# A change to a kernel

A Trainium2 kernel in Tile. Each change is traced through the code before it is run; then its result is given, and at the end why.

## The inputs

From the reference program:

~~~python
D_MODEL = 1024
BATCH = 1
SEQ = 256
DEPTH = 1
HG_HEADS = 8
HG_DK = 128
HG_DV = 128
HG_WIDTH = HG_HEADS * HG_DK
HG_VWIDTH = HG_HEADS * HG_DV
HG_CHUNK = 64
NORM_EPS = 1e-5
RW_HEAD = 64
RW_HEADS = D_MODEL // RW_HEAD
RW_WIDTH = RW_HEADS * RW_HEAD
DECAY_LORA = 64
AAA_LORA = 64
MV_LORA = 32
GATE_LORA = 128
RW_LN_EPS = 64e-5
RW_SPLITS = (RW_WIDTH, RW_WIDTH, RW_WIDTH, DECAY_LORA, DECAY_LORA, AAA_LORA, GATE_LORA)
RW_COLS = 3 * RW_WIDTH + 2 * DECAY_LORA + AAA_LORA + GATE_LORA
IN_SPLITS = (HG_WIDTH, HG_WIDTH, HG_WIDTH, HG_VWIDTH, HG_VWIDTH, RW_COLS, D_MODEL, D_MODEL)
IN_COLS = 3 * HG_WIDTH + 2 * HG_VWIDTH + RW_COLS + 2 * D_MODEL
N_EXPERTS = 32
TOP_K = 4
D_EXPERT = D_MODEL
SWIGLU_ALPHA = 1.702
SWIGLU_LIMIT = 7.0
MOE_BLOCK = 256
DN_ALPHA = (2 * DEPTH) ** 0.25
DN_BETA = (8 * DEPTH) ** -0.25
kernel_name = 'hgrn2_rwkv7_gated_moe_deepnorm_encoder'
~~~

The reference program's inputs, by name, type and shape:

~~~text
x: float32 [1, 256, 1024]
w_in: float32 [1, 1024, 10560]
hg_lb_logits: float32 [1, 1024]
hg_norm_w: float32 [1, 128]
rw_mu: float32 [1, 3392]
rw_w0: float32 [1, 2, 1024]
rw_w_up: float32 [1, 2, 64, 1024]
rw_a0: float32 [1, 1024]
rw_a_up: float32 [1, 64, 1024]
rw_g_up: float32 [1, 128, 1024]
rw_k_k: float32 [1, 1024]
rw_k_a: float32 [1, 1024]
rw_r_k: float32 [1, 16, 64]
rw_lnx_w: float32 [1, 1024]
rw_lnx_b: float32 [1, 1024]
rw_v_down: float32 [0, 1024, 32]
rw_v_up: float32 [0, 32, 1024]
rw_v0: float32 [0, 1024]
proj_a: float32 [1, 1024, 1024]
proj_b: float32 [1, 1024, 1024]
w_out: float32 [1, 1024, 1024]
ln1_g: float32 [1, 1024]
ln1_b: float32 [1, 1024]
router_w: float32 [1, 1024, 32]
router_b: float32 [1, 32]
moe_w1: float32 [1, 32, 1024, 2048]
moe_b1: float32 [1, 32, 2048]
moe_w2: float32 [1, 32, 1024, 1024]
moe_b2: float32 [1, 32, 1024]
ln2_g: float32 [1, 1024]
ln2_b: float32 [1, 1024]
~~~

## The kernel

This version passes the check below. Parts that the changes do not touch are left out, as marked.

~~~python
import math
from contextlib import ExitStack
import concourse.bass as bass
import concourse.tile as tile
from concourse import mybir
from concourse._compat import with_exitstack
F32 = mybir.dt.float32
F32R = mybir.dt.float32r
BF16 = mybir.dt.bfloat16
I32 = mybir.dt.int32
AF = mybir.ActivationFunctionType
OP = mybir.AluOpType
PSUM = bass.MemoryType.PSUM
P = 128
S = 256
D = 1024
KT = 8
KAPPA = math.exp(-0.5)
ALPHA = 2.0 ** 0.25
NE = 32
C_HQ, C_FF, C_FB, C_HI, C_OG = 0, 1024, 2048, 3072, 4096
C_RW = 5120
C_LORA = C_RW + 3072
C_GA, C_GB = 8512, 9536
STEPS = 8
QUARTER = 90.0
NW = 3
RB = 3
LA = 3
NG = 4
def rb(h):
    return 64 * (1 - h)
def qb(h, d):
    return rb(h) + (32 if d == 0 else 0)
def qk(h, d):
    return rb(h) + (0 if d == 0 else 32)
@with_exitstack
def tile_encoder(ctx: ExitStack, tc: tile.TileContext, A, out):
    nc = tc.nc
    V, SC, G, T = nc.vector, nc.scalar, nc.gpsimd, nc.tensor
    const = ctx.enter_context(tc.tile_pool(name="const", bufs=1))
    jp = const.tile([P, P], I32, name="jp")
    G.iota(jp, pattern=[[1, P]], base=0, channel_multiplier=-1)
    ident = const.tile([P, P], F32, name="ident")
    V.tensor_scalar(ident, jp, 0.0, None, op0=OP.is_equal)
    tri = const.tile([P, P], F32, name="tri")
    V.tensor_scalar(tri, jp, 0.0, None, op0=OP.is_gt)
    ones = const.tile([P, P], F32, name="ones")
    V.memset(ones, 1.0)
    w_in = A["w_in"][0]
    def rsqrt(pool, src, n, scale, eps, floor=False):
        s = pool.tile([P, n], F32, name="nw_s")
        if floor:
            V.tensor_scalar(s, src, eps, None, op0=OP.max)
        else:
            V.tensor_scalar(s, src, scale, eps, op0=OP.mult, op1=OP.add)
        y = pool.tile([P, n], F32, name="nw_y")
        t = pool.tile([P, n], F32, name="nw_t")
        V.tensor_scalar(y.bitcast(I32), s.bitcast(I32), 1, None, op0=OP.logical_shift_right)
        V.tensor_scalar(y.bitcast(I32), y.bitcast(I32), -1, 0x5F3759DF, op0=OP.mult, op1=OP.add)
        for _ in range(3):
            V.tensor_tensor(out=t, in0=s, in1=y, op=OP.mult)
            V.scalar_tensor_tensor(out=t, in0=t, scalar=-0.5, in1=y, op0=OP.mult, op1=OP.mult)
            V.scalar_tensor_tensor(out=y, in0=t, scalar=1.5, in1=y, op0=OP.add, op1=OP.mult)
        return y
    front = ExitStack()
    ps = front.enter_context(tc.tile_pool(name="ps", bufs=3, space=PSUM))
    fc = front.enter_context(tc.tile_pool(name="fc", bufs=1))
    def bank(tag, bufs=None):
        return ps.tile([P, 512], F32, name="bank_" + tag, tag=tag, bufs=bufs)
    bd, bs, bc, bh, by = (lambda t=t, n=n: bank(t, n) for t, n in (("d", 3), ("p", 1), ("c", 2), ("h", 1), ("y", 1)))
    def cp(eng, out, in_):
        if eng is SC:
            SC.activation(out, in_, AF.Copy)
        else:
            eng.tensor_copy(out, in_)
    late = ctx.enter_context(tc.tile_pool(name="late", bufs=1, side="right"))
    X = late.tile([P, KT, S], F32, name="xT0", tag="r", bufs=4)
    obT = late.tile([P, KT, S], F32, name="obT", tag="r", bufs=4)
    oaT = late.tile([P, KT, S], F32, name="oaT", tag="r", bufs=4)
    ring = front.enter_context(tc.tile_pool(name="ring", bufs=3))
    def split(hi, lo, src, eng):
        SC.activation(hi, src, AF.Copy)
        eng.tensor_tensor(out=lo, in0=src, in1=hi.bitcast(F32), op=OP.subtract)
    hlp = [None]
    recent = [None]
    def run_all(gen):
        try:
            while True:
                next(gen)
        except StopIteration as s:
            return s.value
    def dense(*args, **kw):
        return run_all(dense_parts(*args, **kw))
    def dense_parts(w, c0, mov, tok=False, tiles=(0, 1)):
        b = bd()
        pair = isinstance(mov, tuple)
        n, last = 0, (3 if pair else 1) * KT * len(tiles) - 1
        for kh in range(2):
            wt = ring.tile([P, 4, 256], F32, name="wt")
            recent[0] = nc.sync.dma_start(out=wt, in_=w[512 * kh:512 * kh + 512, c0:c0 + 256].rearrange("(k p) n -> p k n", p=P))
            for kq in range(2):
                wq = wt[:, 2 * kq:2 * kq + 2, :]
                if pair:
                    wh = hlp[0].tile([P, 2, 256], F32R, name="wh")
                    wl = hlp[0].tile([P, 2, 256], F32R, name="wl")
                    split(wh, wl, wq, V)
                    terms = ((wh, mov[0]), (wl, mov[0]), (wh, mov[1]))
                else:
                    terms = ((wq, mov),)
                for k in range(2):
                    kk = 4 * kh + 2 * kq + k
                    for hh in tiles:
                        c = slice(hh * P, hh * P + P)
                        o = b[:, hh * 256:hh * 256 + 256]
                        for ws, xs_ in terms:
                            lhsT, rhs = (xs_[:, kk, c], ws[:, k, :]) if tok else (ws[:, k, c], xs_[:, kk, :])
                            T.matmul(o, lhsT=lhsT, rhs=rhs, start=n == 0, stop=n == last)
                            n += 1
                yield 1.3
        return b
    ld = tc.alloc_tile_pool(name="ld", bufs=1)
    x_tok = ld.tile([P, 2, D], F32, name="x_tok")
# ... lines 124 to 126 left out
    prm = ld.tile([P, P], F32, name="prm")
# ... lines 128 to 134 left out
    n = 0
    for name, src, cnt in rows:
        row[name] = n
        if len(src.shape) == 2 and name == "w0":
            src = src.rearrange("a (t p) -> (a t) p", p=P)
        elif name == "rk":
            src = src.rearrange("(t a) k -> t (a k)", a=2)
        else:
            src = src.rearrange("(t p) -> t p", p=P)
        nc.scalar.dma_start(out=prm[n:n + cnt, :], in_=src)
        n += cnt
    for k in range(0, KT, 2):
        b = bd()
        for kk in range(2):
# ... lines 149 to 154 left out
    T.transpose(out=b[:, :nrow], in_=prm[:nrow, :], identity=ident[:nrow, :nrow])
    pv = fc.tile([P, nrow], F32, name="pv")
    V.tensor_copy(pv, b[:, :nrow])
    hm = fc.tile([P, nrow], F32, name="hm")
    V.tensor_scalar(hm, pv, 0.5, None, op0=OP.mult)
    om = fc.tile([P, nrow], F32, name="om")
# ... lines 161 to 163 left out
    id64 = fc.tile([P, 64], F32, name="id64")
    V.tensor_tensor(out=id64, in0=ident[:, 0:64], in1=ident[:, 64:128], op=OP.add)
    blk = fc.tile([P, P], F32, name="blk")
# ... lines 167 to 169 left out
    jm = ld.tile([P, 32], F32, name="jm")
# ... lines 171 to 173 left out
    smask = fc.tile([P, 2, 64], F32, name="smask")
# ... lines 175 to 178 left out
    umask = fc.tile([P, 4], I32, name="umask")
# ... lines 180 to 183 left out
    half = fc.tile([P, 2], F32, name="half")
    m16 = fc.tile([P, 32], F32, name="m16")
    V.memset(m16, 0.0)
    pi = fc.tile([P, 1], I32, name="pi")
    G.iota(pi, pattern=[[0, 1]], base=0, channel_multiplier=1)
    V.tensor_scalar(pi, pi, 16, None, op0=OP.bitwise_and)
# ... lines 190 to 195 left out
    reset = fc.tile([P, S], F32, name="reset")
    V.memset(reset, 1.0)
    V.memset(reset[:, 0:S:32], 0.0)
    ii = ld.tile([P, 2, 32], I32, name="ii")
    G.iota(ii[:, 0, :], pattern=[[0, 32]], base=0, channel_multiplier=1)
    G.iota(ii[:, 1, :], pattern=[[1, 32]], base=0, channel_multiplier=0)
    xo = ld.tile([P, 32], I32, name="xo")
    V.tensor_tensor(out=xo, in0=ii[:, 0, :], in1=ii[:, 1, :], op=OP.bitwise_xor)
    V.tensor_scalar(xo, xo, 31, None, op0=OP.bitwise_and)
    lmask = fc.tile([P, 6, 32], I32, name="lmask")
    V.tensor_scalar(lmask[:, 0, :], xo, 0, None, op0=OP.is_equal)
    xs = ld.tile([P, 32], I32, name="xs")
    for l in range(5):
        V.tensor_scalar(xs, xo, l, None, op0=OP.logical_shift_right)
        V.tensor_scalar(lmask[:, l + 1, :], xs, 1, None, op0=OP.is_equal)
    gb1 = late.tile([P, 16], F32, name="gb1")
    V.tensor_copy(gb1, pv[:, row["g1"]:row["g1"] + 16])
    rwt = late.tile([P, KT, NE], F32, name="rwt")
    nc.scalar.dma_start(out=rwt, in_=A["router_w"][0].rearrange("(k p) e -> p k e", p=P))
    rbt = late.tile([P, NE], F32, name="rbt")
    rsrc = A["router_b"][0]
    nc.scalar.dma_start(out=rbt, in_=bass.AP(tensor=rsrc.tensor, offset=rsrc.offset, ap=[[0, P], [1, NE]]))
    def col(t, name, j=0):
        return t[:, row[name] + j:row[name] + j + 1]
    hl = pv[:, row["hl"]:row["hl"] + 8]
    sm = fc.tile([P, 4, 8], F32, name="sm")
    V.tensor_tensor(out=sm[:, 0], in0=hl, in1=hl, op=OP.subtract)
    SC.activation(sm[:, 1], sm[:, 0], AF.Exp)
    V.reciprocal(sm[:, 0], sm[:, 1])
    V.tensor_tensor(out=sm[:, 2], in0=sm[:, 0], in1=sm[:, 1], op=OP.mult)
    lbt = fc.tile([P, 2, 8], F32, name="lbt")
    V.tensor_tensor(out=lbt[:, 0], in0=sm[:, 2], in1=sm[:, 2], op=OP.subtract)
    V.tensor_scalar(lbt[:, 1], lbt[:, 0], -0.5, 0.5, op0=OP.mult, op1=OP.add)
    V.tensor_tensor(out=lbt[:, 0], in0=lbt[:, 0], in1=lbt[:, 1], op=OP.add)
    ld.release()
    bias = late.tile([P, 4, 768], BF16, name="bias")
    sel = late.tile([P, 32], BF16, name="sel")
    V.tensor_tensor(out=sel, in0=ident[:, 0:32], in1=ident[:, 64:96], op=OP.add)
    V.tensor_tensor(out=sel, in0=sel, in1=ident[:, 96:128], op=OP.add)
    def split_biases(tmp, g):
        bg = bias[:, g]
        fg = tmp.tile([P, 2, STEPS, 2, 32], F32, name="BK").rearrange("p d i s t -> p (d i s t)")[:, :768]
        for c0, src in ((0, A["moe_b1"][0]), (512, A["moe_b2"][0])):
            n = src.shape[1] // 4
            with tc.issue_after(recent[0].ins):
                nc.scalar.dma_start(out=fg[:, c0:c0 + n], in_=bass.AP(tensor=src.tensor, offset=src.offset + 32 * g * n,
                                                                      ap=[[0, 4], [n, 32], [1, n]]))
        SC.activation(bg, fg, AF.Copy)
        V.tensor_tensor(out=fg, in0=fg, in1=bg, op=OP.subtract)
        SC.activation(bg[64:128], fg[64:128], AF.Copy)
        V.tensor_tensor(out=bg[96:128], in0=fg[96:128], in1=bg[96:128], op=OP.subtract)
    sh = front.enter_context(tc.tile_pool(name="sh", bufs=1))
    pads = [fc.tile([P, S + 2], F32, name=f"pad{i}") for i in range(2)]
# ... lines 249 to 251 left out
    def shift(dst, src, name, j=0, n=P):
        pad = pads[npad[0] % 2]
        npad[0] += 1
        cp(SC, pad[:n, 1:S + 1], src)
        t1 = sh.tile([P, S], F32, name="sh_t")
        SC.activation(t1[:n], src, AF.Copy, scale=col(om, name, j)[:n])
        s = sh.tile([P, S], F32, name="sh_s")
        V.tensor_tensor(out=s[:n], in0=pad[:n, 0:S], in1=pad[:n, 2:S + 2], op=OP.add)
        V.scalar_tensor_tensor(out=dst, in0=s[:n], scalar=col(hm, name, j)[:n], in1=t1[:n],
                               op0=OP.mult, op1=OP.add)
    def sigmoid(dst, src, bias=None):
        SC.activation(dst, src, AF.Tanh, scale=0.5, **({} if bias is None else dict(bias=bias)))
        V.tensor_scalar(dst, dst, 0.5, 0.5, op0=OP.mult, op1=OP.add)
    lora = fc.tile([P, 3, S], F32, name="lora")
# ... lines 266 to 274 left out
    def dense_stream(rw, tmp, hp):
# ... lines 276 to 284 left out
        for t_ in ("A", "B"):
            g = late.tile([P, 2, 512], F32, name="gate2", tag=t_)
# ... lines 287 to 289 left out
        for n, t_ in enumerate(("kt", "k0", "sq", "sg")):
            yield from gate_part(C_GA + 256 * n, [tmp.tile([P, 512], F32, name="gate", tag=t_)])
            split_biases(tmp, n)
        done.add("gates")
    def prepare_stream(rw, tmp):
        for c in range(4):
            yield ("at", c * QUARTER + 15)
            yield ("need", f"run{c - 2}")
            yield ("need", f"k{c}")
            yield from rwkv_prepare(c, rw, tmp)
    def mix_stream(hp):
        for c in range(4):
            yield ("at", c * QUARTER + 50)
            yield ("need", f"in{c}")
            yield from hgrn_mix(c, hp)
            done.add(f"mix{c}")
        hp.release()
        pools["s"] = ctx.enter_context(tc.tile_pool(name="ringS", bufs=1, side="right")), 2
        done.add("ring")
    def run_stream(rw, W):
        for c in range(4):
            yield ("at", c * QUARTER + 70)
            yield ("need", f"inv{c}")
            yield from rwkv_run(c, rw, W)
            done.add(f"run{c}")
# ... lines 315 to 337 left out
    def rwkv_columns(qi, rw, tmp):
        kt = tmp.tile([P, 2, S], F32, name="kt")
        AS = late.tile([P, 2, 2, S], F32, name="AS", tag="A")
        vT = rw.tile([P, 2, S], F32, name="vT")
        box[f"col{qi}"] = kt, AS, vT
        def column(i, dst):
            b = yield from dense_parts(w_in, C_RW + 1024 * i + 256 * qi, X)
            for r in range(2):
                shift(dst[:, r], b[:, r * S:(r + 1) * S], "mu", 8 * i + 2 * qi + r)
            done.add("krv"[(1, 0, 2).index(i)] + str(qi))
        for i in (1, 0, 2):
            yield from column(i, (AS[:, :, 1], kt, vT)[i])
    def rwkv_prepare(qi, rw, tmp):
        kt, AS, vT = box[f"col{qi}"]
        L = [late.tile([P, 2, 16, 64], F32, name="L", tag="l", bufs=4) for _ in range(2)]
        Y = rw.tile([P, 16, 32], F32, name="Y", bufs=2)
        bon = rw.tile([P, 2, S], F32, name="bon", bufs=2)
        BS = rw.tile([P, 2, STEPS - 1, 2, 64], F32, name="BS", bufs=2)
        scl = rw.tile([P, 2, 2, STEPS - 1], F32, name="scl", bufs=2)
        vt = rw.tile([P, 2, 2, P], F32, name="vt", bufs=2)
        box[f"prep{qi}"] = L, Y, vt, bon, BS, scl
        cq = slice(256 * qi, 256 * qi + 256)
        wup = tmp.tile([P, 256], F32, name="wup")
        nc.scalar.dma_start(out=wup, in_=A["rw_w_up"][0].rearrange("a l n -> (a l) n")[:, cq])
        aup = tmp.tile([64, 256], F32, name="aup")
        nc.scalar.dma_start(out=aup, in_=A["rw_a_up"][0][:, cq])
        KB = late.tile([P, 2, 2, S], F32, name="KB", tag="B")
        k0 = tmp.tile([P, 2, S], F32, name="k0")
        sq = tmp.tile([P, 2, S], F32, name="sq")
# ... lines 367 to 384 left out
        V.tensor_tensor(out=AS[:, :, 0], in0=k0, in1=b.rearrange("p (r s) -> p r s", r=2), op=OP.mult)
        sqb = tmp.tile([P, 2, S], F32, name="sqb", tag="sq")
# ... lines 387 to 394 left out
        def pair(r):
# ... lines 396 to 398 left out
            sg = tmp.tile([P, 2, S], F32, name="sg", tag="sg")
# ... lines 400 to 406 left out
            at = tmp.tile([P, S], F32, name="at")
# ... lines 408 to 422 left out
            ee = late.tile([P, 2048], F32, name="ee", tag="e")
# ... lines 424 to 427 left out
            E = ee[:, 0:1024].rearrange("p (a s) -> p a s", a=4)
# ... lines 429 to 434 left out
            hc = tmp.tile([P, 2, 7], F32, name="hc")
# ... lines 436 to 440 left out
            EXB = ee[:, 1024:1536].rearrange("p (a s) -> p a s", a=2)
# ... lines 442 to 446 left out
            BK = tmp.tile([P, 2, STEPS, 2, 32], F32, name="BK")
# ... lines 448 to 481 left out
        def inverse():
            ee = late.tile([P, 2048], F32, name="ee", tag="e")
            Q = ee[:, 0:512].rearrange("p (n t) -> p n t", n=16)
            N = tmp.tile([P, 16, 16], F32, name="N", tag="k0")
            R = tmp.tile([P, 64], F32, name="R")
            RS = tmp.tile([P, 16, 32], F32, name="RS", tag="sg")
            def blocks(ap, q, d):
                v = ap.rearrange("p n (u t) -> p t u n", u=2)
                return v if d == 0 else v[:, ::-1, ::-1, :]
# ... lines 491 to 512 left out
            XB = ee[:, 512:1024].rearrange("p (n t) -> p n t", n=16)
# ... lines 514 to 540 left out
    def rwkv_run(qi, rw, W):
        L, Y, vt, bon, BS, scl = box[f"prep{qi}"]
        gup = rw.tile([P, 256], F32, name="gup")
# ... lines 544 to 549 left out
        def values(i):
            for d in range(2):
                c = 7 - i if d else i
                for h in range(2):
                    cp(SC, W[qk(h, d):qk(h, d) + 32, i % NW, :, 2 * h + d, :],
                       vt[32 * (c % 4):32 * (c % 4) + 32, c // 4, :, 64 * h:64 * h + 64])
        def outputs(i):
            for r in range(2):
                for h in range(2):
                    for d in range(2):
                        c = 7 - i if d else i
                        T.matmul(yv[32 * (c % 4):32 * (c % 4) + 32, c // 4, r, h, :], lhsT=L[h][:, d, 8 * r + i, 32:64],
                                 rhs=W[:, i % NW, r, 2 * h + d, :], start=c % 4 not in begun, stop=i >= 6 and r + h == 2)
                        begun.add(c % 4)
        def step_operand(i):
            Zi = rw.tile([P, 2, 2, 2, 64], F32, name="Z", bufs=3)
# ... lines 566 to 581 left out
        def chain():
# ... lines 583 to 588 left out
            for i in range(STEPS):
# ... lines 590 to 601 left out
                g = rw.tile([P, 2, 64], F32, name="gs")
# ... lines 603 to 630 left out
        def finish():
            st = rw.tile([P, 8, 6], F32, name="gn_st")
            mv = rw.tile([P, 8, 2], F32, name="gn_mv")
# ... lines 634 to 636 left out
            for n in range(8):
                V.bn_aggr(mv[:, n, :], st[:, n, :])
            yield 1
            rs = rsqrt(rw, mv[:, :, 1], 8, 1.0, 64e-5)
            yn = rw.tile([P, 4, P], F32, name="yn", tag="Z", bufs=3)
            ynv = yn.rearrange("p a (h v) -> p (a h) v", h=2)
            for n in range(8):
                V.tensor_scalar(ynv[:, n, :], yg[:, n, :], mv[:, n, 0:1], rs[:, n:n + 1],
                                op0=OP.subtract, op1=OP.mult)
            yield 2
# ... lines 647 to 662 left out
    def hgrn_in(g, hp):
        N2 = 2 * S
        q = hp.tile([P, N2], F32, name="hq", tag="hq")
        FT = hp.tile([P, 2, N2], F32, name="FT")
        b = yield from dense_parts(w_in, C_HQ + 256 * g, X)
        cp(V, q, b)
        for d, c in ((1, C_FF), (0, C_FB)):
            b = yield from dense_parts(w_in, c + 256 * g, X)
            SC.activation(FT[:, d], b, AF.Tanh, scale=0.5)
            for hh in range(2):
                f = FT[:, d, hh * S:(hh + 1) * S]
                jj = 2 * g + hh
                SC.activation(f, f, AF.Identity, scale=lbt[:, 1, jj:jj + 1], bias=lbt[:, 0, jj:jj + 1])
        done.add(f"f{g}")
        vt = hp.tile([P, 2, 256], F32, name="hv")
        og = hp.tile([P, N2], F32, name="og")
# ... lines 679 to 682 left out
        b = yield from dense_parts(w_in, C_OG + 256 * g, X)
        SC.activation(og, b, AF.Tanh, scale=0.5)
        V.scalar_tensor_tensor(out=og, in0=og, scalar=1.0, in1=b, op0=OP.add, op1=OP.mult)
        done.add(f"og{g}")
    def hgrn_mix(g, hp):
        N2 = 2 * S
        q, FT, vt, og = box[f"in{g}"]
        QQ = hp.tile([P, 2, N2], F32, name="QQ")
        KK = hp.tile([P, 2, N2], F32, name="KK")
        V.tensor_tensor(out=QQ, in0=FT, in1=q.unsqueeze(1).to_broadcast([P, 2, N2]), op=OP.mult)
        V.tensor_scalar(KK[:, ::-1, :], FT, -1.0, 1.0, op0=OP.mult, op1=OP.add)
        As = hp.tile([P, 4, 32], F32, name="As")
        Am = hp.tile([P, 2, 2, S], F32, name="Am")
        def pick(tt, h):
            base = tt[:, 0, :]
            return bass.AP(tensor=base.tensor, offset=base.offset,
                           ap=[base.ap[0], [2 * h, N2 // (2 * h)], [N2 + h, 2], [1, h]])
        def tpick(tt, nb, h, off, st):
            base = tt[:, 0, :]
            return bass.AP(tensor=base.tensor, offset=base.offset + off,
                           ap=[base.ap[0], [2, N2 // (2 * h)], [st, 2], [0, h]])
        def sub(ap, tok, n, h):
            nb = max(1, n // (2 * h))
            b0 = tok // (2 * h)
            return ap[:, b0:b0 + nb]
        b = bh()
        bv = b[:, :128].rearrange("p (a t) -> p a t", a=4)
        for hh in range(2):
            for m in range(8):
                r0 = 32 * (m % 4)
                tk = slice(hh * S + 32 * m, hh * S + 32 * m + 32)
                o = bv[r0:r0 + 32, 2 * hh + m // 4, :]
                T.matmul(o, lhsT=KK[:, 0, tk], rhs=q[:, tk], start=True, stop=False)
                T.matmul(o, lhsT=KK[:, 1, tk], rhs=q[:, tk], start=False, stop=True)
        cp(SC, As, bv)
        yield 1
        nb = N2
        for l in range(8):
            h = 1 << l
            qa, ka = pick(QQ, h), pick(KK, h)
            if l < 5:
                KS = hp.tile([P, N2], F32, name="KS", tag="hq")
# ... lines 725 to 754 left out
            elif l == 6:
                b = bh()
                bv = b[:, :256].rearrange("p (a s t) -> p a s t", a=2, s=2)
                for hh in range(2):
                    for sh_ in range(2):
                        for sd in range(2):
                            s0 = hh * S + P * sh_ + 64 * sd
                            t0 = hh * S + P * sh_ + 64 * (1 - sd)
                            T.matmul(bv[64 * sd:64 * sd + 64, hh, sh_, :], lhsT=KK[:, sd, s0:s0 + 64],
                                     rhs=QQ[:, 1 - sd, t0:t0 + 64], start=True, stop=True)
                for sd in range(2):
                    r0 = slice(64 * sd, 64 * sd + 64)
                    for sh_ in range(2):
                        c0 = P * sh_ + 64 * (1 - sd)
                        cp(V, Am[r0, sh_, :, c0:c0 + 64], bv[r0, :, sh_, :])
            else:
                b = bh()
                bv = b.rearrange("p (a s t) -> p a s t", a=2, s=2)
# ... lines 773 to 779 left out
            if l < 7:
                st = (FT[:, 1, 0:1].offset - FT[:, 0, 0:1].offset)
                (V, V, G)[l % 3].tensor_tensor(out=qa, in0=qa, in1=tpick(FT, nb, h, 1, st - 1), op=OP.mult)
                V.tensor_tensor(out=ka, in0=ka, in1=tpick(FT, nb, h, st + 1, -st - 1), op=OP.mult)
                if l < 6:
                    nb //= 2
# ... lines 786 to 796 left out
        ms = hp.tile([P, 4], F32, name="hms")
        on = hp.tile([P, 4, P], F32, name="hon", tag="hq")
        for a in range(4):
            SC.activation(on[:, a, :], ov[:, a, :], AF.Square, accum_out=ms[:, a:a + 1])
        yield 2
        rs = rsqrt(hp, ms, 4, 1.0 / P, 1e-5)
        for a in range(4):
            V.tensor_scalar(on[:, a, :], ov[:, a, :], rs[:, a:a + 1], None, op0=OP.mult)
# ... lines 805 to 811 left out
    tmp = tc.alloc_tile_pool(name="tmp", bufs=1)
    hp = tc.alloc_tile_pool(name="hp", bufs=1, side="right")
    gates = []
    def gate_part(w, tiles):
        for n, g in enumerate(tiles):
            b = yield from dense_parts(w_in, w + 256 * n, X)
            fetch()
            SC.activation(g, b, AF.Tanh, scale=0.5)
            gates.append(g)
    NA, NBB = 4, RB
# ... lines 822 to 825 left out
    def slot(shape):
        key = order[turn[0] % len(order)]
        turn[0] += 1
        pool, n_ = pools[key]
        return pool.tile(shape, F32, name="ring_" + key, tag=key, bufs=n_)
    def at(src, e):
        return src[e] if isinstance(e, int) else src[bass.ds(e, 1)].squeeze(0)
    def load(e, n):
        if n < KT:
            t = slot([P, 2 * D])
            nc.sync.dma_start(out=t, in_=at(w1d, e)[n * P:(n + 1) * P, :])
        else:
            t = slot([P, 2, D])
            k = 2 * (n - KT)
            nc.sync.dma_start(out=t, in_=at(w2d, e)[k * P:(k + 2) * P, :].rearrange("(k p) n -> p k n", p=P))
        return t
    ahead = []
    seq = [(0, n) for n in range(KT)]
    for e in range(NE):
        nxt = [(e + 1, n) for n in range(KT) if e < NE - 1]
        seq += nxt[:LA] + [(e, n) for n in range(KT, 12)] + nxt[LA:]
    steps = [0]
    def fetch(n=None):
        if n is None:
            n = (2, 1, 2, 2, 0)[steps[0]] if steps[0] < 5 else 1
            steps[0] += 1
        for _ in range(n):
            i = len(ahead)
            if i >= order.index("b"):
                return
            k = order[i]
            m = order[:i].count(k)
            want = dict(l="run2" if m < 2 else "run3", s="ring", e="e", p="runs" if m < NA - 2 else "m", q="m",
                        r=("gates", "gates", "ob", "oa")[m % 4])[k]
            if want not in done:
                return
            with tc.issue_after(recent[0].ins):
                ahead.append(load(*seq[i]))
    with tc.tile_pool(name="rw", bufs=1) as rw:
        W = rw.tile([P, NW, 2, 4, 64], F32, name="W")
# ... lines 866 to 871 left out
    ringA = ctx.enter_context(tc.tile_pool(name="ringA", bufs=1, side="right"))
    pools.update(p=(ringA, NA), q=(ringA, 2))
    def deviations(pool, st):
        mv = pool.tile([P, 2, 2], F32, name="ln_mv")
        for t in range(2):
            V.bn_aggr(mv[:, t, :], st[:, t].rearrange("p a b -> p (a b)"))
        sd = rsqrt(pool, mv[:, :, 1], 2, 1.0, 1e-5)
        nb = pool.tile([P, 2], F32, name="ln_nb")
        V.scalar_tensor_tensor(out=nb, in0=mv[:, :, 0], scalar=-1.0, in1=sd, op0=OP.mult, op1=OP.mult)
        return mv, sd, nb
    lg = late.tile([P, 2, NE + 4], F32, name="lg")
    V.memset(lg[:, :, NE:], -3.0e38)
    radd = late.tile([P, 2, NE], F32, name="radd")
    b = by()
    for k in range(KT):
        T.matmul(b[:, NE:2 * NE], lhsT=gb1[:, 8 + k:9 + k].to_broadcast([P, P]), rhs=rwt[:, k, :],
                 start=k == 0, stop=False)
    V.tensor_tensor(out=rwt, in0=rwt, in1=gb1[:, 0:8].unsqueeze(2).to_broadcast([P, KT, NE]), op=OP.mult)
    for k in range(KT):
        T.matmul(b[:, 0:NE], lhsT=ones, rhs=rwt[:, k, :], start=False, stop=k == KT - 1)
    V.tensor_copy(radd.rearrange("p a e -> p (a e)"), b[:, :2 * NE])
    V.tensor_tensor(out=radd[:, 1], in0=radd[:, 1], in1=rbt, op=OP.add)
    with tc.tile_pool(name="mg", bufs=1) as mg, tc.tile_pool(name="hlp", bufs=4) as hlp[0]:
        obh, obl = (ringA.tile([P, KT, S], F32R, name=n_, tag="q", bufs=2) for n_ in ("obh", "obl"))
        oah, oal = (ringA.tile([P, KT, S], F32R, name=n_, tag="p", bufs=NA) for n_ in ("oah", "oal"))
        for which, (hi, lo, o, wp) in enumerate(((obh, obl, obT, A["proj_b"][0]),
                                                 (oah, oal, oaT, A["proj_a"][0]))):
            for g in range(4):
                js = slice(2 * g, 2 * g + 2)
                split(hi[:, js], lo[:, js], o[:, js], V)
            done.add("oa" if which else "ob")
            if which:
                mh, ml = (ringA.tile([P, KT, S], F32R, name=n_, tag="q", bufs=2) for n_ in ("mh", "ml"))
            for g in range(4):
# ... lines 906 to 909 left out
                if which:
                    js = slice(2 * g, 2 * g + 2)
                    V.tensor_tensor(out=gt, in0=gt, in1=gates[g], op=OP.add)
                    gv = gt.rearrange("p (k s) -> p k s", k=2)
                    SC.activation(mh[:, js], gv, AF.Copy, scale=0.5)
                    V.scalar_tensor_tensor(out=ml[:, js], in0=gv, scalar=0.5, in1=mh[:, js].bitcast(F32),
                                           op0=OP.mult, op1=OP.subtract)
        st = mg.tile([P, 2, 4, 6], F32, name="ln_st")
        logits = by()
        x1 = [late.tile([P, D], F32, name="x1", tag=t_) for t_ in ("A", "B")]
        for t in range(2):
            nc.scalar.dma_start(out=x1[t], in_=xsrc[:, t, :])
        for g in range(4):
# ... lines 923 to 925 left out
            for t in range(2):
                V.scalar_tensor_tensor(out=x1[t][:, c], in0=x1[t][:, c], scalar=ALPHA,
                                       in1=b[:, 256 * t:256 * t + 256], op0=OP.mult, op1=OP.add)
                V.bn_stats(st[:, t, g, :], x1[t][:, c])
            b = bh()
            for k in range(2):
# ... lines 932 to 934 left out
            xT = tmp.tile([P, 2, S], F32, name="xT", tag=("kt", "k0")[g % 2])
# ... lines 936 to 941 left out
        fetch(20)
        mv, sd, nb = deviations(mg, st)
        for t in range(2):
            V.scalar_tensor_tensor(out=lg[:, t, :NE], in0=radd[:, 0], scalar=nb[:, t:t + 1], in1=radd[:, 1],
                                   op0=OP.mult, op1=OP.add)
            V.scalar_tensor_tensor(out=lg[:, t, :NE], in0=logits[:, t * NE:(t + 1) * NE], scalar=sd[:, t:t + 1],
                                   in1=lg[:, t, :NE], op0=OP.mult, op1=OP.add)
        SC.activation(x1[1], x1[1], AF.Identity, scale=sd[:, 1:2], bias=nb[:, 1:2])
        V.tensor_scalar(x1[0], x1[0], mv[:, 0, 0:1], sd[:, 0:1], op0=OP.subtract, op1=OP.mult)
    tmp.release()
    front.close()
    mo = ctx.enter_context(tc.tile_pool(name="mo", bufs=1))
    m2 = ctx.enter_context(tc.tile_pool(name="m2", bufs=2))
    pools["b"] = (ctx.enter_context(tc.tile_pool(name="ringB", bufs=1)), NBB)
    ps_acc = ctx.enter_context(tc.tile_pool(name="ps_acc", bufs=1, space=PSUM))
    ps_w = ctx.enter_context(tc.tile_pool(name="ps_w", bufs=1, space=PSUM))
    def tpb():
        return ps_w.tile([P, 512], F32, name="tpb")
    def ypb():
        return ps_w.tile([P, 512], F32, name="ypb")
    def hpb():
        return ps_w.tile([P, 512], F32, name="hpb", bufs=2)
    def four():
        return [[ps_acc.tile([P, 512], F32, name=f"acc{t}{j}") for j in range(2)] for t in range(2)]
    gbr = mo.tile([32, P], F32, name="gbr")
    for i, name in enumerate(("ln1_g", "ln1_b", "ln2_g", "ln2_b")):
        nc.scalar.dma_start(out=gbr[8 * i:8 * i + 8, :], in_=A[name][0].rearrange("(q n) -> q n", n=P))
    io64 = mo.tile([P, 64], F32, name="io64")
    G.iota(io64, pattern=[[1, 64]], base=1, channel_multiplier=0, allow_small_or_imprecise_dtypes=True)
    top = mo.tile([P, 2, 8], F32, name="top")
    mk = mo.tile([P, 2, NE], F32, name="mk")
    gate = mo.tile([P, 2, NE], F32, name="gate")
    posm = mo.tile([P, 2, NE], F32, name="posm")
    ngm = mo.tile([P, 2], F32, name="ngm")
    gs = mo.tile([P, 2], F32, name="gsum")
    rep = mo.tile([P, 2, NE + 4], F32, name="rep")
    for t in range(2):
        V.max(out=top[:, t, :], in_=lg[:, t, :NE])
    V.memset(top[:, :, 4:8], -3.0e38)
    for t in range(2):
        V.match_replace(out=rep[:, t, :], in_to_replace=top[:, t, :], in_values=lg[:, t, :], imm_value=3.0e38)
    V.tensor_tensor(out=mk, in0=rep[:, :, :NE], in1=lg[:, :, :NE], op=OP.not_equal)
    b = tpb()
    T.matmul(b[:, 0:NE], lhsT=tri, rhs=mk[:, 0, :], start=True, stop=True)
    T.matmul(b[:, NE:2 * NE], lhsT=tri, rhs=mk[:, 1, :], start=True, stop=False)
    T.matmul(b[:, NE:2 * NE], lhsT=ones, rhs=mk[:, 0, :], start=False, stop=True)
    V.scalar_tensor_tensor(out=posm, in0=b[:, :2 * NE].rearrange("p (t e) -> p t e", t=2), scalar=1.0, in1=mk,
                           op0=OP.add, op1=OP.mult)
    V.tensor_scalar(ngm, top[:, :, 0], -1.0, None, op0=OP.mult)
    for t in range(2):
        SC.activation(gate[:, t, :], lg[:, t, :NE], AF.Exp, bias=ngm[:, t:t + 1])
    V.tensor_tensor(out=gate, in0=gate, in1=mk, op=OP.mult)
    V.tensor_reduce(gs, gate, axis=mybir.AxisListType.X, op=OP.add)
    V.reciprocal(gs, gs)
    V.tensor_tensor(out=gate, in0=gate, in1=gs.unsqueeze(2).to_broadcast([P, 2, NE]), op=OP.mult)
    def spread(o, i, c):
        for q in range(4):
            r = 8 * i + 4 * c + q
            T.matmul(o[:, q * P:(q + 1) * P], lhsT=ident[:32, r:r + 1].to_broadcast([32, P]), rhs=gbr,
                     start=q == 0, stop=q == 3)
    batches = [list(range(0, 2))] + [list(range(e, min(e + NG, NE))) for e in range(2, NE, NG)]
    GAIN = 14
    def slots_of(es):
        oh = m2.tile([P, 2, NG, 64], F32, name="oh", bufs=1)
        n = len(es)
        V.tensor_tensor(out=oh[:, :, :n], in0=io64.unsqueeze(1).unsqueeze(1).to_broadcast([P, 2, n, 64]),
                        in1=posm[:, :, es[0]:es[0] + n].unsqueeze(3).to_broadcast([P, 2, n, 64]), op=OP.is_equal)
        return oh
    def gated(oh, es):
        ohg = m2.tile([P, 2, NG, 64], F32, name="ohg", bufs=1)
        n = len(es)
        G.tensor_tensor(out=ohg[:, :, :n], in0=oh[:, :, :n],
                        in1=gate[:, :, es[0]:es[0] + n].unsqueeze(3).to_broadcast([P, 2, n, 64]), op=OP.mult)
        return ohg
    def pick_tokens(oh, ne, bare):
        xg = m2.tile([P, KT, NG, 64], F32, name="xg")
        def part(k):
# ... lines 1019 to 1025 left out
            for kk in range(2):
                n = k + kk
                if bare:
                    SC.activation(xg[:, n, :ne], bv[:, kk, :ne], AF.Identity, scale=gb1[:, n:n + 1], bias=gb1[:, 8 + n:9 + n])
                else:
                    SC.activation(xg[:, n, :ne], bv[:, kk, :ne], AF.Copy)
        return xg, [lambda k=k: part(k) for k in range(0, KT, 2)]
    def places(ohg, ei):
        ot = m2.tile([P, S], F32R, name="ot")
        sg = m2.tile([P, 1], F32, name="slotg")
        b = tpb()
        for t in range(2):
            for j in range(2):
                T.matmul(b[64 * j:64 * j + 64, t * P:(t + 1) * P], lhsT=ohg[:, t, ei, :], rhs=ident,
                         start=True, stop=True)
        SC.activation(b[:, :S], b[:, :S], AF.Copy, accum_out=sg)
        V.tensor_scalar(ot, b[:, :S], 0.0, None, op0=OP.is_gt)
        return ot, sg
    class Expert:
        def __init__(self, xg, ei, ws, bias1, bias2):
            self.xg, self.ei, self.bias1, self.bias2 = xg, ei, bias1, bias2
            self.w1 = ws[:KT]
            self.w2 = [ws[KT + k // 2][:, k % 2] for k in range(KT)]
        def first(self, ks):
            if ks[0] == 0:
                self.hbs = [hpb(), hpb()]
                self.bias1(self.hbs)
            for k in ks:
                for cc in range(2):
                    for j in range(2):
                        c0 = j * 1024 + cc * 512
                        T.matmul(self.hbs[cc][64 * j:64 * j + 64, :], lhsT=self.xg[:, k, self.ei, :],
                                 rhs=self.w1[k][:, c0:c0 + 512], start=False, stop=k == KT - 1)
        def places(self, ohg):
            self.ot, self.sg = places(ohg, self.ei)
        def activate(self):
            self.act = act = m2.tile([P, 512], F32, name="act", bufs=1)
            glu = [m2.tile([P, 256], F32, name="glu") for _ in range(2)]
            sgm = [m2.tile([P, 256], F32, name="sgm") for _ in range(2)]
            lin = [act[:, cc * 256:cc * 256 + 256] for cc in range(2)]
            for cc in range(2):
                V.tensor_scalar(glu[cc], self.hbs[cc][:, 0:512:2], 7.0, None, op0=OP.min)
                V.tensor_scalar(lin[cc], self.hbs[cc][:, 1:512:2], 7.0, -7.0, op0=OP.min, op1=OP.max)
                SC.activation(sgm[cc], glu[cc], AF.Sigmoid, scale=1.702)
            for cc in range(2):
                V.scalar_tensor_tensor(out=lin[cc], in0=lin[cc], scalar=1.0, in1=glu[cc], op0=OP.add, op1=OP.mult)
                V.tensor_tensor(out=lin[cc], in0=lin[cc], in1=sgm[cc], op=OP.mult)
        def transpose(self):
            self.aT = m2.tile([P, 4, P], F32, name="aT", bufs=1)
            b = tpb()
            for c in range(4):
                T.transpose(out=b[:, c * P:(c + 1) * P], in_=self.act[:, c * P:(c + 1) * P], identity=ident)
            SC.activation(self.aT.rearrange("p c s -> p (c s)"), b, AF.Copy)
        def second(self):
            yb = ypb()
            self.bias2(yb)
            for k, j in ([(k, j) for k in range(6) for j in range(2)] + [(k, j) for j in range(2) for k in (6, 7)]):
                T.matmul(yb[64 * j:64 * j + 64, :], lhsT=self.aT[:, k % 4, 64 * (k // 4):64 * (k // 4) + 64],
                         rhs=self.w2[k][:, j * 512:(j + 1) * 512], start=False, stop=k == KT - 1)
            yh = m2.tile([P, 512], F32R, name="yh", bufs=1)
            yl = m2.tile([P, 512], F32R, name="yl", bufs=1)
            SC.activation(yh, yb, AF.Copy, scale=self.sg)
            V.scalar_tensor_tensor(out=yl, in0=yb, scalar=self.sg, in1=yh.bitcast(F32), op0=OP.mult, op1=OP.subtract)
            self.y = yh, yl
        def scatter(self, acc, first, last):
            for n, y in enumerate(self.y):
                for t in range(2):
                    for j in range(2):
                        T.matmul(acc[t][j], lhsT=self.ot[64 * j:64 * j + 64, t * P:(t + 1) * P],
                                 rhs=y[64 * j:64 * j + 64, :], start=first and n == 0, stop=last and n == 1)
    def bias_parts(e):
        bt, r = bias[:, e // 8], 4 * (e % 8)
        def pick(q):
            return sel[:, r + q:r + q + 1].to_broadcast([P, 64])
        def bias1(hbs):
            for cc in range(2):
                for j in range(2):
                    T.matmul(hbs[cc][64 * j:64 * j + 64, :], lhsT=pick(2 * j + cc), rhs=bt[:, 0:512], start=True, stop=False)
        def bias2(yb):
            for c in range(2):
                for j in range(2):
                    T.matmul(yb[64 * j:64 * j + 64, c * 256:(c + 1) * 256], lhsT=pick(2 * j + c), rhs=bt[:, 512:768],
                             start=c == 0, stop=False)
        return bias1, bias2
    def bias_rows(e):
        def pick(q):
            return ident[0:4, q:q + 1].to_broadcast([4, 64])
        def bias1(hbs):
            b1r = m2.tile([4, 512], F32, name="b1r", tag="aT", bufs=1)
            nc.scalar.dma_start(out=b1r, in_=at(A["moe_b1"][0], e).rearrange("(q n) -> q n", q=4))
            for cc in range(2):
                for j in range(2):
                    T.matmul(hbs[cc][64 * j:64 * j + 64, :], lhsT=pick(2 * j + cc), rhs=b1r, start=True, stop=False)
        def bias2(yb):
            b2r = m2.tile([4, 256], F32, name="b2r", tag="glu")
            nc.scalar.dma_start(out=b2r, in_=at(A["moe_b2"][0], e).rearrange("(q n) -> q n", q=4))
            for c in range(2):
                for j in range(2):
                    T.matmul(yb[64 * j:64 * j + 64, c * 256:(c + 1) * 256], lhsT=pick(2 * j + c), rhs=b2r,
                             start=c == 0, stop=False)
        return bias1, bias2
    acc = four()
    aid = mo.tile([P, P], F32, name="aid")
    fin = mo.tile([P, 2, D], F32, name="fin", tag="fin")
    def gains2():
        for i in range(2):
            for c in range(2):
                b = tpb()
                spread(b, 2 + i, c)
                SC.activation(fin[:, i, c * 512:(c + 1) * 512], b, AF.Copy)
    cnt = mo.tile([P, 1], F32, name="cnt")
    cnti = mo.tile([P, 1], I32, name="cnti")
    def weights(e):
        while seq.index((e, 11)) >= len(ahead):
            ahead.append(load(*seq[len(ahead)]))
        return [ahead[seq.index((e, n))] for n in range(12)]
    def begin(e):
        b = batches[which[e]]
        return Expert(picked[which[e]][0], e - b[0], weights(e), *bias_parts(e))
    def counts():
        b = tpb()
        for t in range(2):
            T.matmul(b[:, :NE], lhsT=ones, rhs=mk[:, t, :], start=t == 0, stop=t == 1)
        V.tensor_reduce(cnt, b[:, :NE], axis=mybir.AxisListType.X, op=OP.max)
        V.tensor_copy(cnti, cnt)
    def residual():
        V.tensor_scalar(aid, ident, ALPHA, None, op0=OP.mult)
        for i, op in ((0, OP.mult), (1, OP.add)):
            for c in range(2):
                b = tpb()
                spread(b, i, c)
                for t in range(2):
                    xs = x1[t][:, c * 512:(c + 1) * 512]
                    V.tensor_tensor(out=xs, in0=xs, in1=b, op=op)
        for t in range(2):
            for j in range(2):
                T.matmul(acc[t][j], lhsT=aid, rhs=x1[t][:, j * 512:(j + 1) * 512], start=False, stop=False)
    which = {e: n for n, b in enumerate(batches) for e in b}
    with tc.manual_schedule(engines={mybir.EngineType.PE, mybir.EngineType.DVE, mybir.EngineType.Activation}):
        oh = slots_of(batches[0])
        picked = {0: pick_tokens(oh, len(batches[0]), True)}
        parts = picked[0][1]
        cur = begin(0)
        parts[0]()
        parts[1]()
        cur.first([0, 1])
        parts[2]()
        cur.first([2, 3])
        parts[3]()
        cur.first([4])
        ohg = gated(oh, batches[0])
        prev, todo = None, []
        for e in range(NE):
            n, b = which[e], batches[which[e]]
            if e == GAIN:
                residual()
            if e:
                cur.first([3, 4])
                prev.scatter(acc, e == 1, False)
            cur.first([5])
            cur.places(ohg)
            if e == b[0] and n + 1 < len(batches):
                oh = slots_of(batches[n + 1])
                picked[n + 1] = pick_tokens(oh, len(batches[n + 1]), e < GAIN)
                todo = list(picked[n + 1][1])
            if e == b[-1] and n + 1 < len(batches):
                ohg = gated(oh, batches[n + 1])
            cur.first([6, 7])
            cur.activate()
            for _ in range(-(-len(todo) // (b[-1] - e + 1))):
                todo.pop(0)()
            if e == 2:
                counts()
            if e == GAIN + 2:
                gains2()
            prev = cur
            if e + 1 < NE:
                cur = begin(e + 1)
                cur.first([0, 1])
            prev.transpose()
            if e + 1 < NE:
                cur.first([2])
            prev.second()
        prev.scatter(acc, False, True)
    most = nc.values_load(cnti[0:1, 0:1], min_val=0, max_val=S)
    with tc.If(most > 64):
        for t in range(2):
            for j in range(2):
                V.tensor_copy(fin[:, t, j * 512:(j + 1) * 512], acc[t][j])
        for blk_ in range(1, S // 64):
            with tc.For_i(0, NE, 1) as e:
                pc = m2.tile([P, 2, 2], F32, name="pc")
                oh = m2.tile([P, 2, NG, 64], F32, name="oh", bufs=1)
                ohg = m2.tile([P, 2, NG, 64], F32, name="ohg", bufs=1)
                for t in range(2):
                    V.tensor_copy(pc[:, t, 0:1], posm[:, t, bass.ds(e, 1)])
                    V.tensor_copy(pc[:, t, 1:2], gate[:, t, bass.ds(e, 1)])
                    V.tensor_scalar(oh[:, t, 0], io64, 64.0 * blk_, pc[:, t, 0:1], op0=OP.add, op1=OP.is_equal)
                    V.tensor_scalar(ohg[:, t, 0], oh[:, t, 0], pc[:, t, 1:2], None, op0=OP.mult)
                ws = [load(e, n) for n in range(12)]
                xg, parts = pick_tokens(oh, 1, False)
                for part in parts:
                    part()
                x = Expert(xg, 0, ws, *bias_rows(e))
                x.first(range(KT))
                x.places(ohg)
                x.activate()
                x.transpose()
                x.second()
                x.scatter(acc, True, True)
                for t in range(2):
                    for j in range(2):
                        f = fin[:, t, j * 512:(j + 1) * 512]
                        V.tensor_tensor(out=f, in0=f, in1=acc[t][j], op=OP.add)
        for t in range(2):
            for j in range(2):
                V.tensor_copy(acc[t][j], fin[:, t, j * 512:(j + 1) * 512])
        gains2()
    st = mo.tile([P, 2, 2, 6], F32, name="ln_st2")
    for c in range(2):
        for t in range(2):
            V.bn_stats(st[:, t, c, :], acc[t][c])
    osrc = out[0].rearrange("(t p) d -> p t d", p=P)
    mv = mo.tile([P, 2, 2], F32, name="ln_mv2")
    for t in range(2):
        V.bn_aggr(mv[:, t, :], st[:, t].rearrange("p a b -> p (a b)"))
    nm = mo.tile([P, 2], F32, name="ln_nm")
    V.tensor_scalar(nm, mv[:, :, 0], -1.0, None, op0=OP.mult)
    f = [[x1[t][:, c * 512:(c + 1) * 512] for c in range(2)] for t in range(2)]
    cols = [slice(c * 512, c * 512 + 512) for c in range(2)]
    for c in range(2):
        SC.activation(f[1][c], acc[1][c], AF.Identity, bias=nm[:, 1:2])
        G.tensor_tensor(out=f[1][c], in0=f[1][c], in1=fin[:, 0, cols[c]], op=OP.mult)
    sd = rsqrt(mo, mv[:, :, 1], 2, 1.0, 1e-5)
    for c in range(2):
        V.scalar_tensor_tensor(out=f[0][c], in0=acc[0][c], scalar=nm[:, 0:1], in1=fin[:, 0, cols[c]],
                               op0=OP.add, op1=OP.mult)
    for t in range(2):
        for c in range(2):
            V.scalar_tensor_tensor(out=f[t][c], in0=f[t][c], scalar=sd[:, t:t + 1], in1=fin[:, 1, cols[c]],
                                   op0=OP.mult, op1=OP.add)
            (nc.sync, nc.scalar)[t].dma_start(out=osrc[:, t, cols[c]], in_=f[t][c])
_INS = ['x', 'w_in', 'hg_lb_logits', 'hg_norm_w', 'rw_mu', 'rw_w0', 'rw_w_up', 'rw_a0', 'rw_a_up', 'rw_g_up',
        'rw_k_k', 'rw_k_a', 'rw_r_k', 'rw_lnx_w', 'rw_lnx_b', 'proj_a', 'proj_b', 'w_out', 'ln1_g', 'ln1_b',
        'router_w', 'router_b', 'moe_w1', 'moe_b1', 'moe_w2', 'moe_b2', 'ln2_g', 'ln2_b']
def kernel(**inputs):
    import numpy as _np
    import concourse.bacc as _bacc
    from concourse.bass_utils import run_bass_kernel_spmd as _run
    nc = _bacc.Bacc("TRN2", target_bir_lowering=False, num_devices=1, dynamic_dma_scratch_size=1024)
    arrays, aps = {}, {}
    for name in _INS:
        a = _np.ascontiguousarray(inputs[name])
        arrays[f"in_{name}_dram"] = a
        aps[name] = nc.dram_tensor(f"in_{name}_dram", a.shape, mybir.dt.from_np(a.dtype), kind="ExternalInput").ap()
    out = nc.dram_tensor("out_0_dram", (1, S, D), F32, kind="ExternalOutput").ap()
# ... lines 1282 to 1286 left out
~~~

## The check

Each version is built for the chip and then run in the instruction-level simulator with its race detector on. The run must end, and the outputs must be finite and agree with the reference within bounds. A version can fail by a data race, a semaphore race, a deadlock, NaN or inf, wrong values, a read of memory that it has not written, or a refusal by the build. The simulator fills memory that was never written with NaN and refuses most reads of bytes that still belong to an earlier tile. Tile gives a tile its slot at its first write; tiles of one tag take their slots in the order in which the code first writes them, while other ready work may be reordered; a deadlock over slots is found when the kernel is built.

## Change 1, to the kernel above

~~~diff
--- before.py
+++ after.py
@@ -48,7 +48,7 @@
     ones = const.tile([P, P], F32, name="ones")
     V.memset(ones, 1.0)
     w_in = A["w_in"][0]
-    def rsqrt(pool, src, n, scale, eps, floor=False):
+    def rsqrt(pool, src, n, scale, eps, floor=False, V=V):
         s = pool.tile([P, n], F32, name="nw_s")
         if floor:
             V.tensor_scalar(s, src, eps, None, op0=OP.max)
@@ -843,7 +843,8 @@
     seq = [(0, n) for n in range(KT)]
     for e in range(NE):
         nxt = [(e + 1, n) for n in range(KT) if e < NE - 1]
-        seq += nxt[:LA] + [(e, n) for n in range(KT, 12)] + nxt[LA:]
+        la = KT if e == NE - 2 else LA
+        seq += nxt[:la] + [(e, n) for n in range(KT, 12)] + nxt[la:]
     steps = [0]
     def fetch(n=None):
         if n is None:
@@ -1088,11 +1089,10 @@
             V.scalar_tensor_tensor(out=yl, in0=yb, scalar=self.sg, in1=yh.bitcast(F32), op0=OP.mult, op1=OP.subtract)
             self.y = yh, yl
         def scatter(self, acc, first, last):
-            for n, y in enumerate(self.y):
-                for t in range(2):
-                    for j in range(2):
-                        T.matmul(acc[t][j], lhsT=self.ot[64 * j:64 * j + 64, t * P:(t + 1) * P],
-                                 rhs=y[64 * j:64 * j + 64, :], start=first and n == 0, stop=last and n == 1)
+            for n, t, j in ([(n, t, j) for t in range(2) for n in range(2) for j in range(2)] if last else
+                            [(n, t, j) for n in range(2) for t in range(2) for j in range(2)]):
+                T.matmul(acc[t][j], lhsT=self.ot[64 * j:64 * j + 64, t * P:(t + 1) * P],
+                         rhs=self.y[n][64 * j:64 * j + 64, :], start=first and n == 0, stop=last and n == 1)
     def bias_parts(e):
         bt, r = bias[:, e // 8], 4 * (e % 8)
         def pick(q):
@@ -1196,6 +1196,8 @@
                 todo.pop(0)()
             if e == 2:
                 counts()
+            if e == 4:
+                most = nc.values_load(cnti[0:1, 0:1], min_val=0, max_val=S)
             if e == GAIN + 2:
                 gains2()
             prev = cur
@@ -1205,9 +1207,26 @@
             prev.transpose()
             if e + 1 < NE:
                 cur.first([2])
+            if e + 1 == NE - 1:
+                break
             prev.second()
-        prev.scatter(acc, False, True)
-    most = nc.values_load(cnti[0:1, 0:1], min_val=0, max_val=S)
+        last = cur
+        last.first([3, 4])
+        last.first([5])
+        last.places(ohg)
+        last.first([6, 7])
+        last.activate()
+        prev.second()
+        last.transpose()
+        prev.scatter(acc, False, False)
+        last.second()
+        last.scatter(acc, False, True)
+        st = mo.tile([P, 2, 2, 6], F32, name="ln_st2")
+        def sums():
+            for t in range(2):
+                for c in range(2):
+                    V.bn_stats(st[:, t, c, :], acc[t][c])
+        sums()
     with tc.If(most > 64):
         for t in range(2):
             for j in range(2):
@@ -1240,11 +1259,8 @@
         for t in range(2):
             for j in range(2):
                 V.tensor_copy(acc[t][j], fin[:, t, j * 512:(j + 1) * 512])
+        sums()
         gains2()
-    st = mo.tile([P, 2, 2, 6], F32, name="ln_st2")
-    for c in range(2):
-        for t in range(2):
-            V.bn_stats(st[:, t, c, :], acc[t][c])
     osrc = out[0].rearrange("(t p) d -> p t d", p=P)
     mv = mo.tile([P, 2, 2], F32, name="ln_mv2")
     for t in range(2):
@@ -1253,13 +1269,11 @@
     V.tensor_scalar(nm, mv[:, :, 0], -1.0, None, op0=OP.mult)
     f = [[x1[t][:, c * 512:(c + 1) * 512] for c in range(2)] for t in range(2)]
     cols = [slice(c * 512, c * 512 + 512) for c in range(2)]
-    for c in range(2):
-        SC.activation(f[1][c], acc[1][c], AF.Identity, bias=nm[:, 1:2])
-        G.tensor_tensor(out=f[1][c], in0=f[1][c], in1=fin[:, 0, cols[c]], op=OP.mult)
-    sd = rsqrt(mo, mv[:, :, 1], 2, 1.0, 1e-5)
-    for c in range(2):
-        V.scalar_tensor_tensor(out=f[0][c], in0=acc[0][c], scalar=nm[:, 0:1], in1=fin[:, 0, cols[c]],
-                               op0=OP.add, op1=OP.mult)
+    sd = rsqrt(mo, mv[:, :, 1], 2, 1.0, 1e-5, V=G)
+    for t in range(2):
+        for c in range(2):
+            V.scalar_tensor_tensor(out=f[t][c], in0=acc[t][c], scalar=nm[:, t:t + 1], in1=fin[:, 0, cols[c]],
+                                   op0=OP.add, op1=OP.mult)
     for t in range(2):
         for c in range(2):
             V.scalar_tensor_tensor(out=f[t][c], in0=f[t][c], scalar=sd[:, t:t + 1], in1=fin[:, 1, cols[c]],
~~~

### Trace

1. The diff, hunk by hunk.
   - `rsqrt(..., V=V)`: the engine becomes a parameter. Tags `nw_s`, `nw_y`, `nw_t` are unchanged.
   - `la = KT if e == NE - 2 else LA`: reorders the end of `seq`, so the ring slots (tags l, s, e, p, q, r, b) of the last loads.
   - `scatter`: loop nest t, n, j when `last`. Touches the four `acc` banks.
   - `if e == 4: most = nc.values_load(...)`: moved from after the loop; reads `cnti`.
   - Loop broken at e = 30; expert 31 written out with a different order of `second`, `transpose`, `scatter`. Touches `act`, `aT`, `yh`, `yl`, `ot`, `slotg`, `tpb`, `ypb`, `hpb`.
   - `st` and `sums()` made before the If; `sums()` again inside it.
   - Tail: `rsqrt` on `G`, and all four centred products on `V` from `acc`, replacing the ACT and GpSimd pair for t = 1.

2. `seq` in numbers. The first 8 entries are (0,0..7), and block e starts at 8 + 12e.
   - Block 28 is 344..355: (29,0..2) at 344-346, (28,8..11) at 347-350, (29,3..7) at 351-355.
   - Block 29 is 356..367: (30,0..2), then (29,8..11) at 359-362, then (30,3..7).
   - Block 30 is now (31,0..7) at 368-375 and (30,8..11) at 376-379. Block 31 is (31,8..11) at 380-383.
   - Every pair still appears once, so the 384 entries and the value of `turn` at the If are unchanged. `weights` finds entries by `seq.index`, so the names stay matched with the tiles.

3. Can the earlier (31,3..7) loads block (30,8..11) in the sync queue? The definition of `order` is left out. The printed tag counts (l 4, s 2, e 1, p 4, q 2, r 4, b 3) suggest 20 slots.
   - With 20, loads 368-375 take the slots of 348-355: (28,9..11) and (29,3..7). The last reader of those is `first([6,7])` of expert 29.
   - Loads 376-379 take 356-359: (30,0..2) and (29,8). Readers are `first([0,1])`, `first([2])` of 30 and `second` of 29, all in the e = 29 trip.
   - Loads 380-383 take 360-363: (29,9..11) and (30,3), read by `second` of 29 and `first([3,4])` of 30.
   - The consumers come later: `first` of 31 begins in trip 30 and `second` of 30 follows it. No cycle appears for this count.

4. Peeled PE order from trip 30: `first([3,4])`, scatter of 29, `first([5])`, `places`, `first([6,7])` of 30, activate 30; then `begin(31)`, `first([0,1])`, transpose 30, `first([2])`, break. After it: `last.first([3,4])`, `[5]`, places, `[6,7]`, activate 31, second 30, transpose 31, scatter 30, second 31, scatter 31.
   - All of k = 0..7 is issued once for expert 31, and the bias start comes in `first` with `ks[0] == 0`.
   - `prev = cur` precedes the break, so `prev` is 30 and `last` is 31.

5. Single-buffered tiles under that order.
   - `act` (bufs=1): act 31 is written after transpose 30 has been issued, and transpose 30 does not depend on it. Released.
   - `aT` (bufs=1): aT 31 is first written in `last.transpose()`, after `prev.second()` has read aT 30. Had these two been swapped, the slot would have deadlocked; they are not.
   - `yh`, `yl` (bufs=1): `prev.scatter` precedes `last.second()`. Closed.
   - `ot`, `slotg` (m2, 2 buffers): 30 and 31 live together, and 29's `ot` was read by its scatter in trip 30. Closed.

6. PSUM and cross-engine order. `hpb` has two buffers: 31's pair follows activate 30, and 31's readers are in activate 31. `tpb` goes to places 31, then transpose 31; the first is read by ACT and DVE before the aT copy is needed. `ypb` goes to yb 30, read by ACT (`yh`) and DVE (`yl`), then yb 31. On DVE, activate 31 waits only for PE work placed before second 30; on ACT, its sigmoid precedes `yh` of 30. No engine waits for a later item of its own list.

7. `ohg` for the peeled expert. `batches` is [0,1], then fours from 2, and the last is [30,31]. `gated` ran at e = 29, so `ohg` holds the last batch, with `ei` = 1 for 31. `todo` is empty in trip 30 since `n + 1 < len(batches)` is false. The values are right.

8. `scatter` with `last`: for each t the sequence is n = 0 with j = 0,1, then n = 1 with j = 0,1. Each `acc[t][j]` gets its n = 0 before its n = 1, so in the loop of the If (first and last both true) start falls on n = 0 and stop on n = 1. Each `acc` tile fills its own 2 KiB bank, so a start clears no other sum; the Trainium skill's PSUM page makes the cleared region that bank.

9. `values_load` at e = 4. `cnti` is written by `counts()` at e = 2, and no later line rewrites it. The instruction waits on DVE work that sits earlier in every manual list. PE, DVE and ACT pass it and continue; SP and GpSimd wait for a value needing only weights loaded by then. `most` is bound before the If, and no dynamic loop lies between.

10. `sums()` and `st`. The name `st` is bound just before `def sums` and not rebound in this scope later. The first call follows `last.scatter(acc, False, True)`; Tile orders the DVE reads after the PE writes. When the If runs, `acc` is rewritten from `fin` and `sums()` refreshes `st`, before `gains2()` overwrites `fin`. Both paths leave `st` matching `acc`.

11. Tail. `scalar_tensor_tensor` reads one PSUM tensor (`acc[t][c]`), an SBUF tensor `fin` and the pointer `nm`: the one-PSUM-input rule holds. (acc + nm)·gain equals the former ACT plus GpSimd result for t = 1. `x1` was last read by `residual()` at e = 14, or is ordered by Tile.

12. `rsqrt` on GpSimd. Its operands are `mv[:, :, 1]` and `mo` tiles, all SBUF, so the ban on PSUM is kept. Each op is elementwise and stays on each core's own partitions; Tile orders the pointer read of `sd`. Is every op legal there? `logical_shift_right` on int32, the int32 multiply-add with 0x5F3759DF, and `scalar_tensor_tensor` were on VectorE before. The Trainium skill does not say that GpSimd refuses them. The seed may round differently there, as fp32 or integer, by some dozens of units, and three Newton steps absorb that. This remains the open doubt, a build refusal.

13. Weighing. No race, cycle or stale read was found. The riskiest new access is `last.transpose()` writing the single `aT`, closed by `prev.second()` placed before it. What stays uncertain is the integer step of `rsqrt` on GpSimd and the register load inside the manual schedule. The forecast is a pass, with a build refusal as the main alternative.

Verdict before the run: it passes the check (chance of passing: 72 in 100).

### Result

The version was refused by the build.

~~~text
AssertionError: tensor_scalar on nc.gpsimd: op0=logical_shift_right and op1=bypass must each be one of bypass, add, subtract, mult, max, min, is_equal, is_gt, is_ge, is_le, is_lt, the Pool engine's TENSOR_SCALAR op set (neuron-cc: NCC_IXCG966 "Instruction engine check failed (Pool)"; a bit-vector op pair is a Vector-engine-only form there, NCC_IBIR766). not_equal and the bit-vector ops run on nc.vector.tensor_scalar; divide, pow, mod and abs_max on neither engine's tensor_scalar
  line 1297, in kernel: tile_encoder(tc, aps, out)
  line 1272, in tile_encoder: sd = rsqrt(mo, mv[:, :, 1], 2, 1.0, 1e-5, V=G)
  line 59, in rsqrt: V.tensor_scalar(y.bitcast(I32), s.bitcast(I32), 1, None, op0=OP.logical_shift_right)
~~~

## Trying a fix

Step 12 left this open. The call at line 1272 passes `V=G`, so line 59's `logical_shift_right` reaches Pool, outside its op set. The integer seed must run on `nc.vector`; the unproven Pool `scalar_tensor_tensor` calls become `tensor_tensor` and a mult/add `tensor_scalar`, keeping Newton on GpSimd.

~~~diff
--- before.py
+++ after.py
@@ -57,10 +57,11 @@
         y = pool.tile([P, n], F32, name="nw_y")
         t = pool.tile([P, n], F32, name="nw_t")
-        V.tensor_scalar(y.bitcast(I32), s.bitcast(I32), 1, None, op0=OP.logical_shift_right)
-        V.tensor_scalar(y.bitcast(I32), y.bitcast(I32), -1, 0x5F3759DF, op0=OP.mult, op1=OP.add)
+        nc.vector.tensor_scalar(y.bitcast(I32), s.bitcast(I32), 1, None, op0=OP.logical_shift_right)
+        nc.vector.tensor_scalar(y.bitcast(I32), y.bitcast(I32), -1, 0x5F3759DF, op0=OP.mult, op1=OP.add)
         for _ in range(3):
             V.tensor_tensor(out=t, in0=s, in1=y, op=OP.mult)
-            V.scalar_tensor_tensor(out=t, in0=t, scalar=-0.5, in1=y, op0=OP.mult, op1=OP.mult)
-            V.scalar_tensor_tensor(out=y, in0=t, scalar=1.5, in1=y, op0=OP.add, op1=OP.mult)
+            V.tensor_tensor(out=t, in0=t, in1=y, op=OP.mult)
+            V.tensor_scalar(t, t, -0.5, 1.5, op0=OP.mult, op1=OP.add)
+            V.tensor_tensor(out=y, in0=t, in1=y, op=OP.mult)
         return y
     front = ExitStack()
~~~

Pool now receives only mult and add forms that the message allows, and `tensor_tensor` with mult, which the kernel already runs there. Scaling by -0.5 is exact, so the Newton values should not move. Tile orders the crossings between Pool and VectorE, and no tile or slot is added. The remaining risk is a second fault hidden by the early refusal, such as `values_load` in the manual schedule or the new ring order. A pass is likelier. Chance of passing: 80 in 100.

The patched version passed the check.

The run confirms that the mended `rsqrt` builds and that the program passes; it was not run on a chip. The patch cures the fault. The seed's two integer ops return to VectorE, so this helper crosses from GpSimd to VectorE and back. Every other `rsqrt` call also takes the longer Newton form, one more op a step, though those calls could have kept `scalar_tensor_tensor`. No run tested that op on GpSimd. The try's "The integer seed must run on `nc.vector`" goes further than the message: it refuses only the shift, while mult and add are in Pool's list, and no run tried the seed's second op there.

## Why change 1 failed

The deciding rule comes from the message: on GpSimd, `tensor_scalar` takes a short list of arithmetic and comparison ops, and the bit-vector ops belong to VectorE. The helper's opening mult/add statement lies inside that list, so the build stopped only at the seed. Before the change the shift was accepted, because `V` inside `rsqrt` was always `nc.vector`.

On a chip. The build refuses this version, so no program exists and nothing reaches a chip.

The trace in hindsight. Step 12 went wrong. It reached the exact line, asked "Is every op legal there?", and treated a ban it had not found as leave, though it kept a build refusal as the open doubt. The printed code gave a hint: every `logical_shift_right`, `bitwise_and` and `bitwise_xor` is issued on `V`, while the printed `G` calls are `iota` and `tensor_tensor`, with no `G.tensor_scalar` at all. That should have raised the weight given to a refusal.

Step 12 also speculated about seed rounding on GpSimd before legality was settled; in the patched version that question does not arise, as the seed is made on VectorE.

Step 11 says `x1` was last read by `residual()` at e = 14. That is likely too early: `pick_tokens` runs with `bare` false from e = 14 on, its parts are issued up to e = 29, and it runs again in the If. Its reading lines are left out, but it adds the gain and bias itself only for batches picked before `residual()` rewrites `x1`, which points to reads of `x1`. Step 11's fallback, that Tile orders the accesses, still holds, so the conclusion is unaffected.

Step 5's aside that swapping `prev.second()` and `last.transpose()` would have deadlocked is unsupported. The ACT write of aT 31 would then wait for `second` of 30 on PE, which does not wait for that write, so the printed order shows no cycle; no run tried it. Step 13 doubted the register load inside the manual schedule; the patched version keeps that load, so it was no fault for the check. Step 7's reason for an empty `todo` in trip 30 is incomplete: the false condition only keeps the list from being refilled, and its four parts were popped one a trip from e = 26 to e = 29.

To carry over. When a change passes a different engine into a helper, check each op in the body against that engine's own op set; here a bit-vector `tensor_scalar` is accepted on `nc.vector` and refused on `nc.gpsimd`.
